# A change to a kernel

A Trainium2 kernel in Tile. Each change is traced through the code before it is run; then its result is given, and at the end why.

## The inputs

From the reference program:

~~~python
D_MODEL = 1024
BATCH = 1
SEQ = 512
DEPTH = 1
DEC_BATCH = 8
DEC_SEQ = 8
PAST_LEN = 4096
PAGE_SIZE = 128
N_MEM = 256
RW_HEAD = 64
RW_WIDTH = D_MODEL
RW_HEADS = RW_WIDTH // RW_HEAD
DECAY_LORA = 64
AAA_LORA = 64
RW_SHIFT = 3 * RW_WIDTH + DECAY_LORA + AAA_LORA
LRU_WIDTH = D_MODEL
LRU_BLOCKS = 16
LRU_BLOCK = LRU_WIDTH // LRU_BLOCKS
CONV_W = 4
LRU_C = 8.0
XA_HEADS = 4
XA_WIDTH = D_MODEL
XA_HEAD = XA_WIDTH // XA_HEADS
N_BRANCH = 3
IN_COLS = RW_SHIFT + RW_WIDTH + 2 * LRU_WIDTH + 2 * XA_WIDTH + N_BRANCH * D_MODEL
NORM_EPS = 1e-6
GN_EPS = 64e-5
L2_EPS = 1e-12
kernel_name = "rwkv7_rglru_xattn_gated_hybrid_step"
_first_inputs = setup_inputs
_narrow_inputs = setup_inputs
~~~

The reference program's inputs, by name, type and shape:

~~~text
x_prompt: float32 [1, 512, 1024]
x_sample: float32 [8, 8, 1024]
mem_prompt: float32 [1, 256, 1024]
state_rwkv: float32 [1, 8, 16, 64, 64]
state_shift: float32 [1, 8, 3200]
state_lru: float32 [1, 8, 1024]
state_conv: float32 [1, 8, 3, 1024]
cache_mem_k: float32 [1, 8, 256, 4, 256]
cache_mem_v: float32 [1, 8, 256, 4, 256]
g_norm: float32 [1, 1024]
w_in: float32 [1, 1024, 11392]
mu_shift: float32 [1, 3200]
w0: float32 [1, 1024]
w_decay: float32 [1, 64, 1024]
a0: float32 [1, 1024]
w_aaa: float32 [1, 64, 1024]
k_k: float32 [1, 1024]
k_a: float32 [1, 1024]
r_k: float32 [1, 16, 64]
gn_g: float32 [1, 1024]
gn_b: float32 [1, 1024]
conv_w: float32 [1, 4, 1024]
conv_b: float32 [1, 1024]
w_rg_a: float32 [1, 16, 64, 64]
b_rg_a: float32 [1, 1024]
w_rg_x: float32 [1, 16, 64, 64]
b_rg_x: float32 [1, 1024]
lru_lambda: float32 [1, 1024]
g_mem: float32 [1, 1024]
w_mem_kv: float32 [1, 1024, 2048]
w_br_a: float32 [1, 1024, 1024]
w_br_b: float32 [1, 1024, 1024]
w_br_c: float32 [1, 1024, 1024]
w_out: float32 [1, 1024, 1024]
g_final: float32 [1024]
~~~

## The kernel

This version passes the check below. Parts that the changes do not touch are left out, as marked.

~~~python
import math
from contextlib import ExitStack
import concourse.bass as bass
import concourse.tile as tile
from concourse import mybir
from concourse._compat import with_exitstack
from concourse.masks import make_identity
F32 = mybir.dt.float32
F32R = mybir.dt.float32r
I32 = mybir.dt.int32
AF = mybir.ActivationFunctionType
ALU = mybir.AluOpType
AX = mybir.AxisListType
PSUM = bass.MemoryType.PSUM
DRAM = bass.MemoryType.DRAM
P = 128
D = 1024
KC = 8
TP = 512
NB = 8
NS = 8
N = TP + NB * NS
HN = N // 2
C = 64
NCH = N // C
HD = 64
NM = 256
XH = 4
XD = 256
NORM_EPS = 1e-6
GN_EPS = 64e-5
L2_EPS = 1e-12
LDC = -0.5 * math.exp(-0.5)
C_U = 0
C_ZA = 3200
C_XB = 4224
C_ZB = 5248
C_Q = 6272
C_ZC = 7296
C_G = 8320
class Kern:
    def __init__(self, ctx, tc, ins, outs):
        self.ctx, self.tc, self.nc = ctx, tc, tc.nc
        self.i, self.o = ins, outs
        nc = self.nc
        self.cst = ctx.enter_context(tc.tile_pool(name="cst", bufs=1, reuse_waits="tile"))
        self.wp = ctx.enter_context(tc.tile_pool(name="wp", bufs=2, reuse_waits="tile"))
        self.psj = ctx.enter_context(tc.tile_pool(name="psj", bufs=2, space=PSUM))
        self.ps = ctx.enter_context(tc.tile_pool(name="ps", bufs=4, space=PSUM))
        self.dq = 0
    def dma(self, out, in_):
        self.nc.sync.dma_start(out, in_)
    def psb(self, name):
        return self.ps.tile([P, 512], F32, tag="ps1", name=name)
    def ps2(self, name):
        return self.psj.tile([P, 1024], F32, tag="psj", name=name)
    def rsqrt(self, pool, y, x, pn, n):
        nc = self.nc
        t = pool.tile([P, n], F32, tag=f"rsq{n}", name="rsq")
        ti = t.bitcast(I32)
        nc.vector.tensor_single_scalar(ti[:pn], x.bitcast(I32), 1, op=ALU.logical_shift_right)
        nc.vector.tensor_scalar(y.bitcast(I32), ti[:pn], -1, 0x5F3759DF, op0=ALU.mult, op1=ALU.add)
        nc.vector.tensor_scalar(x, x, -0.5, None, op0=ALU.mult)
        for _ in range(3):
            nc.vector.tensor_mul(t[:pn], y, y)
            nc.vector.tensor_mul(t[:pn], t[:pn], x)
            nc.vector.scalar_tensor_tensor(y, t[:pn], 1.5, y, op0=ALU.add, op1=ALU.mult)
    def constants(self):
        nc, cst = self.nc, self.cst
        self.ident = cst.tile([P, P], F32, name="ident")
        make_identity(nc, self.ident)
        self.maskc = cst.tile([P, P], F32, name="maskc")
        self.masks = cst.tile([P, P], F32, name="masks")
        with self.tc.tile_pool(name="ctmp", bufs=1, reuse_waits="tile") as tp:
            mb = tp.tile([P, P], F32, name="mb")
# ... lines 76 to 83 left out
            bm = tp.tile([P, 2, 8, 8], F32, name="bm")
            bm2 = tp.tile([P, 2, 8, 8], F32, name="bm2")
# ... lines 86 to 95 left out
            self.bmask = cst.tile([P, 8], F32, name="bmask")
            nc.gpsimd.tensor_copy(self.bmask, bm[:, 0, :, 0])
        self.bm4 = cst.tile([P, 4, 32], F32, name="bm4")
# ... lines 99 to 101 left out
        self.bones = cst.tile([P, P], F32R, name="bones")
# ... lines 103 to 105 left out
        self.bones2 = cst.tile([P, 2], F32, name="bones2")
# ... lines 107 to 109 left out
        self.smask = cst.tile([P, N], F32, name="smask")
# ... lines 111 to 113 left out
    def params(self, tp):
        nc, cst, i = self.nc, self.cst, self.i
        off, srcs = {}, {}
        first = ["g_mem", "g_norm"]
# ... lines 118 to 130 left out
        self.par = cst.tile([P, nt * P], F32, name="par")
        rows = [16] + [min(P, pos - t * P) for t in range(1, nt)]
        raws = [tp.tile([P, P], F32, name=f"praw{t}") for t in range(nt)]
# ... lines 134 to 141 left out
        def fetch(t):
            pt = self.psb(f"pt{t}")
            nc.tensor.transpose(pt[:, :rows[t]], raws[t][:rows[t], :], self.ident[:rows[t], :rows[t]])
            nc.vector.tensor_copy(self.par[:, t * P:t * P + rows[t]], pt[:, :rows[t]])
        self.off = off
        par = self.par
        def pv(nm, j=0, n=1):
            return par[:, off[nm] + j:off[nm] + j + n]
# ... lines 150 to 152 left out
    def derived(self):
        nc, cst, pv = self.nc, self.cst, self.pv
        def der(nm, n):
            return cst.tile([P, n], F32, name=nm)
        self.omu = der("omu", 25)
        nc.vector.tensor_scalar(self.omu, pv("mu_shift", 0, 25), -1.0, 1.0, op0=ALU.mult, op1=ALU.add)
        self.half = der("half", 40)
        for q, nm in enumerate(["w0", "a0", "k_a", "b_rg_a", "b_rg_x"]):
            nc.vector.tensor_scalar(self.half[:, 8 * q:8 * q + 8], pv(nm, 0, 8), 0.5, None, op0=ALU.mult)
        self.w0h, self.a0h, self.kah, self.bah, self.bxh = (self.half[:, 8 * q:8 * q + 8] for q in range(5))
        self.kac = der("kac", 8)
        nc.vector.tensor_scalar(self.kac, self.kah, -1.0, 1.0, op0=ALU.mult, op1=ALU.add)
        self.nkk = der("nkk", 8)
        nc.vector.tensor_scalar(self.nkk, pv("k_k", 0, 8), -1.0, None, op0=ALU.mult)
    def softplus(self):
        nc, pv = self.nc, self.pv
        self.c4 = self.cst.tile([P, 8], F32, name="c4")
        t1 = self.cst.tile([P, 8], F32, name="sp1")
        nc.scalar.activation(t1, pv("lru_lambda", 0, 8), AF.Abs)
        nc.scalar.activation(t1, t1, AF.Exp, scale=-1.0)
        nc.scalar.activation(t1, t1, AF.Ln, bias=1.0)
        nc.vector.tensor_scalar(self.c4, pv("lru_lambda", 0, 8), -1.0, 0.0, op0=ALU.mult, op1=ALU.max)
        nc.vector.tensor_add(self.c4, self.c4, t1)
        nc.vector.tensor_scalar(self.c4, self.c4, -4.0, None, op0=ALU.mult)
    def norm_load(self, tp, src, rows):
        nc = self.nc
        nt = len(src)
        ss = tp.tile([P, nt], F32, name="ss")
        nc.vector.memset(ss, 1.0)
        xs = []
        for t in range(nt):
            x = tp.tile([P, D], F32, name=f"x{t}")
            self.dma(x[:rows[t], :], src[t])
            xs.append(x)
        return xs, ss
    def norm_scale(self, tp, xs, ss, rows):
        nc = self.nc
        nt = len(xs)
        rs = tp.tile([P, nt], F32, name="rs")
        for t in range(nt):
            junk = tp.tile([P, D], F32, tag="junk", name="junk", bufs=1)
            nc.scalar.activation(junk[:rows[t], :], xs[t][:rows[t], :], AF.Square, accum_out=ss[:rows[t], t:t + 1])
        nc.vector.tensor_scalar(ss, ss, 1.0 / D, NORM_EPS, op0=ALU.mult, op1=ALU.add)
        self.rsqrt(tp, rs, ss, P, nt)
        for t in range(nt):
            r = rows[t]
            nc.vector.tensor_scalar(xs[t][:r, :], xs[t][:r, :], rs[:r, t:t + 1], None, op0=ALU.mult)
    def norm_t(self, xs, rows, gname, hi, lo, k):
        nc = self.nc
        tot = sum(rows)
        pt = self.ps2(f"pt{k}")
        c0 = 0
        for x, r in zip(xs, rows):
            nc.tensor.transpose(pt[:, c0:c0 + r], x[:r, k * P:(k + 1) * P], self.ident[:r, :r])
            c0 += r
        g = self.pv(gname, k)
        nc.scalar.activation(hi[:, k, :], pt[:, :tot], AF.Copy, scale=g)
        nc.vector.scalar_tensor_tensor(lo[:, k, :], pt[:, :tot], g, hi[:, k, :].bitcast(F32),
                                       op0=ALU.mult, op1=ALU.subtract)
    def weight(self, w, c0):
        nc = self.nc
        raw = self.wp.tile([P, KC, P], F32, tag="wraw", name="wraw")
        self.dma(raw, w[:, c0:c0 + P].rearrange("(k p) c -> p k c", p=P))
        hi = self.wp.tile([P, KC, P], F32R, tag="whi", name="whi")
        lo = self.wp.tile([P, KC, P], F32R, tag="wlo", name="wlo")
        nc.scalar.copy(hi, raw)
        nc.vector.tensor_sub(lo, raw, hi.bitcast(F32))
        return hi, lo
    def rows_out(self, src, dsts):
        nc = self.nc
        for c0, n, parts in dsts:
            pt = self.psb("ro")
            nc.tensor.transpose(pt[:n, :P], src[:, c0:c0 + n], self.ident)
            rb = self.cst.tile([P, P], F32, tag="rowbuf", name="rowbuf", bufs=2)
            nc.scalar.copy(rb[:n, :], pt[:n, :P])
            for r0, m, d in parts:
                self.dma(d, rb[r0:r0 + m, :])
class Unit:
    def __init__(self, w, c0, x, use, label):
        self.w, self.c0, self.x, self.use, self.label = w, c0, x, use, label
        self.wt = None
class Stream:
    def __init__(self, K):
        self.K = K
        self.first, self.fill = [], []
        self.cur = self.nxt = None
        self.k = 0
        self.done = set()
    def add(self, *units):
        self.first.extend(units)
    def add_fill(self, *units):
        self.fill.extend(units)
    def pick(self):
        if self.first:
            return self.first.pop(0)
        return self.fill.pop(0) if self.fill else None
    def load(self, u):
        if u is not None and u.wt is None:
            u.wt = self.K.weight(u.w, u.c0)
    def step(self):
        K = self.K
# ... lines 254 to 280 left out
        return True
    def go(self, n):
        for _ in range(n):
            if not self.step():
                return
    def until(self, label):
        while label not in self.done:
            assert self.step(), label
def token_ext(t, halo, n=NS):
    pr = t[:, 0:halo + TP]
    sm = t[:, halo + TP:halo + TP + NB * (halo + n)].rearrange("p (b s) -> p b s", s=halo + n)
    return pr, sm
def smp(t):
    return t[:, TP:N].rearrange("p (b s) -> p b s", s=NS)
XE = 3 + TP + NB * (3 + NS)
def spill_units(K, pool):
    nc, w = K.nc, K.i["w_in"][0]
    x = (K.xh, K.xl)
    def tile_():
        return pool.tile([P, XE], F32, tag="flt", name="flt", bufs=2)
    def gate(dst):
        def use(ps):
            t = tile_()[:, 0:N]
            nc.scalar.activation(t, ps, AF.Tanh, scale=0.5)
            K.dma(dst, t)
        return use
    def silu2(dst, src=None):
        def use(ps):
            t = tile_()[:, 0:N]
            nc.scalar.activation(t, ps, AF.Tanh, scale=0.5)
            nc.vector.scalar_tensor_tensor(t, t, 1.0, ps, op0=ALU.add, op1=ALU.mult)
            if src is not None:
                o = tile_()[:, 0:N]
                K.dma(o, src)
                nc.vector.scalar_tensor_tensor(t, t, 0.5, o, op0=ALU.mult, op1=ALU.mult)
            K.dma(dst, t)
        return use
    def conv_in(j):
        def use(ps):
            sc = K.par[:, K.off["state_conv"]:K.off["state_conv"] + 192].rearrange("p (b r j) -> p b r j", b=8, r=3)
            t = tile_()
            xp, xs = token_ext(t, 3)
            nc.gpsimd.memset(xp[:, 0:3], 0.0)
            nc.gpsimd.tensor_copy(xs[:, :, 0:3], sc[:, :, :, j])
            nc.scalar.copy(xp[:, 3:], ps[:, 0:TP])
            nc.scalar.copy(xs[:, :, 3:], smp(ps))
            K.dma(K.xbd[j], t)
        return use
    us = [Unit(w, C_G + D * b + P * j, x, gate(K.gd[b, j]), f"g{b}{j}") for b in (2, 0, 1) for j in range(KC)]
    us += [Unit(w, C_ZC + P * j, x, silu2(K.ocz[j], K.ocd[j]), f"zc{j}") for j in range(KC)]
    us += [Unit(w, C_XB + P * j, x, conv_in(j), f"xb{j}") for j in range(KC)]
    us += [Unit(w, C_ZB + P * j, x, silu2(K.zbd[j]), f"zb{j}") for j in range(KC)]
    return us
def branch_units(K, pool, b, w, oh, ol, place, out=None):
    nc = K.nc
    def mk(j):
        def use(pb):
            t = pool.tile([P, N], F32, tag="gtt", name="gtt", bufs=2)
            K.dma(t, K.gd[b, j])
            m = K.merged[:, j, :]
            if place == "first":
                nc.vector.scalar_tensor_tensor(m, t, 1.0, pb, op0=ALU.add, op1=ALU.mult)
                return
            nc.vector.scalar_tensor_tensor(t, t, 1.0, pb, op0=ALU.add, op1=ALU.mult)
            if place == "mid":
                nc.gpsimd.tensor_add(m, m, t)
            else:
                nc.vector.tensor_add(t, t, m)
                split(nc, out[0][:, j, :], out[1][:, j, :], t, 0.5)
        return Unit(w, P * j, (oh, ol), use, f"br{b}{j}")
    return [mk(j) for j in range(KC)]
def load_split(K, pool, src, oh, ol):
    nc = K.nc
    for k in range(KC):
        t = pool.tile([P, N], F32, tag="oxl", name="oxl", bufs=3)
        K.dma(t, src[k])
        split(nc, oh[:, k, :], ol[:, k, :], t)
def lru_phase(K, o2, then):
    nc, tc, i, pv = K.nc, K.tc, K.i, K.pv
    st = K.st
    lo_st = K.cst.tile([P, 9, 8], F32, name="lru_st")
    cv_st = K.cst.tile([P, 9, 3, 8], F32, name="conv_st")
    with tc.tile_pool(name="lru", bufs=2, reuse_waits="tile") as lp, tc.tile_pool(name="lruc", bufs=1, reuse_waits="tile") as lc:
        wbd = []
        for q, nm in enumerate(("w_rg_a", "w_rg_x")):
            w = lc.tile([P, KC, P], F32, name=f"wbd{q}")
# ... lines 367 to 371 left out
        AE = TP + NB * 9
# ... lines 373 to 375 left out
        def conv(j):
            xe = lp.tile([P, XE], F32, tag="xe", name="xe")
# ... lines 378 to 381 left out
            t = lp.tile([P, XE], F32, tag="cva", name="cva")
            M = XE - 3
# ... lines 384 to 387 left out
            xc = lp.tile([P, N], F32, tag="xc", name="xc")
# ... lines 389 to 392 left out
        def gates(j):
            if j % 4 == 0:
                args[j // 4] = lp.tile([P, 4, N], F32, tag="args", name="args", bufs=1)
# ... lines 396 to 398 left out
            for q, bh in enumerate((K.bah, K.bxh)):
# ... lines 400 to 403 left out
                g = lp.tile([P, N], F32, tag=f"g{q}", name=f"g{q}")
# ... lines 405 to 409 left out
            ae = lp.tile([P, AE], F32, tag="ae", name="ae", bufs=4)
# ... lines 411 to 414 left out
            th = lp.tile([P, AE], F32, tag="th", name="th")[:, 0:N]
# ... lines 416 to 418 left out
            gx = lp.tile([P, N], F32, tag="gx", name="gx", bufs=4)
            nc.vector.scalar_tensor_tensor(gx, gi, 1.0, xc, op0=ALU.add, op1=ALU.mult)
            keep[j] = (ae, gx)
        def scan(j):
            ar = args[j // 4][:, j % 4, :]
            ae, gx = keep[j]
            z2 = lp.tile([P, N], F32, tag="z2", name="z2")
            K.dma(z2, K.zbd[j])
            be = lp.tile([P, AE], F32, tag="th", name="be")
# ... lines 428 to 431 left out
            he = lp.tile([P, XE], F32, tag="cva", name="he")[:, 0:AE]
            nc.vector.tensor_tensor_scan(he, ae, be, 0.0, op0=ALU.mult, op1=ALU.add)
            hp_, hs_ = token_ext(he, 0, 9)
            nc.gpsimd.tensor_copy(lo_st[:, 0, j:j + 1], hp_[:, TP - 1:TP])
            nc.gpsimd.tensor_copy(lo_st[:, 1:9, j:j + 1], hs_[:, :, 8:9])
            o = lp.tile([P, N], F32, tag="g0", name="lo")
            nc.vector.scalar_tensor_tensor(o[:, 0:TP], hp_, 0.5, z2[:, 0:TP], op0=ALU.mult, op1=ALU.mult)
            nc.vector.scalar_tensor_tensor(smp(o), hs_[:, :, 1:9], 0.5, smp(z2), op0=ALU.mult, op1=ALU.mult)
            split(nc, ohl[0][:, j, :], ohl[1][:, j, :], o)
        for j in range(KC):
            conv(j)
            st.go(8 if j < 4 else 4)
            gates(j)
            if j == 0:
                then()
            st.go(8 if j < 4 else 4)
            if j % 4 == 3:
                if j == 3:
                    st.until("br27")
                    ohl = [o2.tile([P, KC, N], F32R, tag=tag, name=tag) for tag in ("oh", "ol")]
                a = args[j // 4]
                nc.scalar.activation(a, a, AF.Sqrt)
                for jj in range(j - 3, j + 1):
                    scan(jj)
                    st.go(3)
    lf = lo_st.rearrange("p a b -> p (a b)")
    K.rows_out(lf, [(0, 72, [(0, 8, K.o["lru_p"].rearrange("a b (j c) -> (a b j) c", c=P)),
# ... lines 459 to 463 left out
    return ohl
def split(nc, hi, lo, src, scale=None):
    if scale is None:
        nc.scalar.copy(hi, src)
        nc.vector.tensor_sub(lo, src, hi.bitcast(F32))
    else:
        nc.scalar.activation(hi, src, AF.Copy, scale=scale)
        nc.vector.scalar_tensor_tensor(lo, src, scale, hi.bitcast(F32), op0=ALU.mult, op1=ALU.subtract)
def memory(K, mh, ml, pool):
    nc, i = K.nc, K.i
    w = i["w_mem_kv"][0]
    nats = {}
    kh, kl = (pool.tile([P, KC, NM], F32R, name=n) for n in ("kh", "kl"))
    vh, vl = (pool.tile([P, 2, D], F32R, name=n) for n in ("vh", "vl"))
    def mk(cb):
        def use(ps):
            kv, c4 = cb // 8, cb % 4
            sb = pool.tile([P, NM], F32, tag="mkv", name="mkv", bufs=2)
            nc.vector.tensor_copy(sb, ps)
            if kv == 0:
                split(nc, kh[:, cb, :], kl[:, cb, :], sb)
            if c4 == 0:
                for mt in range(2):
                    nats[mt] = K.psb("kvn")
            for mt in range(2):
                nc.tensor.transpose(nats[mt][:, P * c4:P * c4 + P], sb[:, P * mt:P * mt + P], K.ident)
            if c4 == 3:
                cc = 512 * (cb % 8 // 4)
                dst = K.o["mem_k_p" if kv == 0 else "mem_v_p"][0, 0].rearrange("m h d -> m (h d)")
                for mt in range(2):
                    nat = pool.tile([P, 512], F32, tag="nat", name="nat", bufs=2)
                    nc.scalar.copy(nat, nats[mt])
                    K.dma(dst[mt * P:(mt + 1) * P, cc:cc + 512], nat)
                    if kv == 1:
                        split(nc, vh[:, mt, cc:cc + 512], vl[:, mt, cc:cc + 512], nat)
        return Unit(w, P * cb, (mh, ml), use, f"kv{cb}")
    return [mk(cb) for cb in range(16)], (kh, kl, vh, vl)
def softmax(K, pool, ps, bufs):
    nc = K.nc
    SC = XD ** -0.5
    mx = pool.tile([P, 4], F32, tag="mx", name="mx", bufs=4)
    nc.vector.tensor_reduce(mx[:, 0:1], ps, axis=AX.X, op=ALU.max)
    nc.vector.tensor_scalar(mx[:, 1:2], mx[:, 0:1], -SC, None, op0=ALU.mult)
    pr = pool.tile([P, NM], F32, tag="pr", name="pr", bufs=bufs)
    nc.scalar.activation(pr, ps, AF.Exp, bias=mx[:, 1:2], scale=SC, accum_out=mx[:, 2:3])
    nc.vector.reciprocal(mx[:, 3:4], mx[:, 2:3])
    nc.vector.tensor_scalar(pr, pr, mx[:, 3:4], None, op0=ALU.mult)
    return pr
def attention(K, xa, xp, kv, more):
    nc, i, st = K.nc, K.i, K.st
    kh, kl, vh, vl = kv
    qs = xa.tile([P, KC, NB * NS], F32, name="qs")
    qp, prs, pT = {}, {}, {}
    def q_unit(j):
        def use(ps):
            h, dc = j // 2, j % 2
            if dc == 0:
                qp[h] = [xa.tile([P, 2, TP], F32R, tag=t, name=t, bufs=2) for t in ("qh", "ql")]
            split(nc, qp[h][0][:, dc, :], qp[h][1][:, dc, :], ps[:, 0:TP])
            nc.scalar.copy(qs[:, j, :], ps[:, TP:N])
        return Unit(i["w_in"][0], C_Q + P * j, (K.xh, K.xl), use, f"q{j}")
    st.add(*[q_unit(j) for j in range(KC)])
    def p_scores(h, n):
        qh, ql = qp[h]
        prs[h] = []
        for tt in range(4):
            ps = K.psb(f"s{h}{tt}")
            for dc in range(2):
                for q, (a, b) in enumerate(((qh, kh), (qh, kl), (ql, kh))):
                    nc.tensor.matmul(ps[:, :NM], a[:, dc, tt * P:(tt + 1) * P], b[:, 2 * h + dc, :],
                                     start=(dc == 0 and q == 0), stop=(dc == 1 and q == 2))
            prs[h].append(softmax(K, xp, ps[:, :NM], 4))
            st.go(n)
    def p_trans(h):
        pth = xp.tile([P, 2, TP], F32R, tag="pth", name="pth")
        ptl = xp.tile([P, 2, TP], F32R, tag="ptl", name="ptl")
        for mt in range(2):
            pt = K.psb(f"pt{h}{mt}")
            for tt in range(4):
                nc.tensor.transpose(pt[:, tt * P:(tt + 1) * P], prs[h][tt][:, mt * P:(mt + 1) * P], K.ident)
            split(nc, pth[:, mt, :], ptl[:, mt, :], pt)
        pT[h] = (pth, ptl)
    def p_out(h):
        pth, ptl = pT[h]
        for dc in range(2):
            po = K.psb(f"o{h}{dc}")
            cc = XD * h + P * dc
            for mt in range(2):
                for q, (a, b) in enumerate(((vh, pth), (vh, ptl), (vl, pth))):
                    nc.tensor.matmul(po, a[:, mt, cc:cc + P], b[:, mt, :],
                                     start=(mt == 0 and q == 0), stop=(mt == 1 and q == 2))
            ob = xp.tile([P, TP], F32, tag="ob", name="ob")
            nc.scalar.copy(ob, po)
            K.dma(K.ocd[2 * h + dc, :, 0:TP], ob)
    psS, psO, pts, qz = {}, {}, {}, {}
    def expand(eng, out, src, n):
        eng.tensor_mul(out, src.unsqueeze(2).to_broadcast([P, n, 4, 32]), K.bm4.unsqueeze(1).to_broadcast([P, n, 4, 32]))
    def rows(src, b, mt):
        t = xp.tile([P, D], F32, tag="kn", name="kn", bufs=5)
        K.dma(t, i[src][0, b, P * mt:P * mt + P].rearrange("p h d -> p (h d)"))
        return t
    def s_keys(g, b):
        if b == 0:
            qz[g] = xp.tile([P, KC, 4, 32], F32, tag="qz", name="qz")
            expand(nc.gpsimd, qz[g], qs[:, :, 32 * g:32 * g + 32], KC)
            psS[g] = K.psb(f"sS{g}")
        kt = xp.tile([P, KC, NM], F32, tag="kt", name="kt", bufs=2)
        for mt in range(2):
            kn = rows("cache_mem_k", 4 * g + b, mt)
            for c in range(2):
                pt = K.psb("skt")
                for u in range(4):
                    nc.tensor.transpose(pt[:, u * P:(u + 1) * P], kn[:, (4 * c + u) * P:(4 * c + u + 1) * P], K.ident)
                dst = kt[:, 4 * c:4 * c + 4, P * mt:P * mt + P]
                src = pt.rearrange("p (a b) -> p a b", b=P)
                if c == 0:
                    nc.scalar.copy(dst, src)
                else:
                    nc.vector.tensor_copy(dst, src)
        for dc in range(2):
            for h in range(XH):
                nc.tensor.matmul(psS[g][32 * h:32 * h + 32, :NM], qz[g][:, 2 * h + dc, b, :], kt[:, 2 * h + dc, :],
                                 start=(b == 0 and dc == 0), stop=(b == 3 and dc == 1), tile_position=(0, 32 * h))
    def s_soft(g):
        pr = softmax(K, xp, psS[g][:, :NM], 4)
        st.go(2)
        pt = K.psb("spt")
        for mt in range(2):
            nc.tensor.transpose(pt[:, mt * P:(mt + 1) * P], pr[:, mt * P:(mt + 1) * P], K.ident)
        pts[g] = xp.tile([P, 2 * XH, 4, 32], F32, tag="pts", name="pts")
        for mt in range(2):
            expand(nc.vector, pts[g][:, XH * mt:XH * mt + XH], pt[:, mt * P:(mt + 1) * P].rearrange("p (h c) -> p h c", c=32), XH)
    def s_values(g, b):
        if b == 0:
            psO[g] = K.psb(f"sO{g}")
        for mt in range(2):
            vn = rows("cache_mem_v", 4 * g + b, mt)
            for h in range(XH):
                nc.tensor.matmul(psO[g][32 * h:32 * h + 32, :XD], pts[g][:, XH * mt + h, b, :], vn[:, XD * h:XD * h + XD],
                                 start=(b == 0 and mt == 0), stop=(b == 3 and mt == 1), tile_position=(0, 32 * h))
    def s_out(g):
        on = xp.tile([P, XD], F32, tag="on", name="on")
        nc.scalar.copy(on, psO[g][:, :XD])
        os_ = xp.tile([P, KC, 32], F32, tag="os", name="os")
        for dc in range(2):
            po = K.psb("sot")
            nc.tensor.transpose(po[:, :P], on[:, dc * P:(dc + 1) * P], K.ident)
            nc.scalar.copy(os_.rearrange("p (h dc) t -> p h dc t", dc=2)[:, :, dc, :], po[:, :P].rearrange("p (h t) -> p h t", t=32))
        K.dma(K.ocd[:, :, TP + 32 * g:TP + 32 * g + 32].rearrange("a p t -> p a t"), os_)
    for h in range(XH):
        st.until(f"q{2 * h + 1}")
        if h == XH - 1:
            st.add_fill(*more)
        p_scores(h, 1)
        st.go(2)
        p_trans(h)
        st.go(3)
        p_out(h)
    for g in range(2):
        for b in range(4):
            s_keys(g, b)
            st.go(3)
        s_soft(g)
        for b in range(4):
            st.go(3)
            s_values(g, b)
        s_out(g)
def rwkv_phase(K):
    nc, tc, i, pv, st = K.nc, K.tc, K.i, K.pv, K.st
    G = 2
    NG = KC // G
    H2 = 2 * NCH
    NQ = 2 * G * H2
    with ExitStack() as es:
        rc = es.enter_context(tc.tile_pool(name="rc", bufs=1, reuse_waits="tile"))
        rg = es.enter_context(tc.tile_pool(name="rg", bufs=G, reuse_waits="tile"))
        rt = es.enter_context(tc.tile_pool(name="rt", bufs=G, reuse_waits="tile"))
        dr = es.enter_context(tc.tile_pool(name="dr", bufs=2, space=DRAM))
        UE = 1 + TP + NB * 9
        PE_ = 8 * 65 + NB * 9
        shst = rc.tile([P, 9, 25], F32, name="shst")
        ue = [rc.tile([P, UE], F32, name=f"ue{q}") for q in range(2)]
        pe2 = rc.tile([P, G, PE_], F32, name="pe")
        pe = [pe2[:, q, :] for q in range(G)]
        rsv = [rc.tile([P, NCH, 2], F32, name=f"rsv{q}") for q in range(G)]
        on2 = rc.tile([P, G, 5, P], F32, name="onat")
        onat = [on2[:, q] for q in range(G)]
        sbd = [rc.tile([P, G, P], F32, name=f"sbd{r}") for r in range(2)]
        sbs = rc.tile([P, NB, P], F32, name="sbs")
# ... lines 653 to 661 left out
        xwh = rc.tile([P, N], F32R, name="xwh")
        xwl = rc.tile([P, N], F32R, name="xwl")
# ... lines 664 to 667 left out
        def u_unit(j, tag, after=None):
            def use(ps):
                dst_full = rt.tile([P, N + C if tag == "v" else N], F32, tag=tag or "k", name=tag or "xwa")
                dst = dst_full[:, 0:N]
                us[j] = dst
                if tag == "v":
                    vp[j] = vt = dst_full
                    nc.gpsimd.memset(vt[:, N:N + C], 0.0)
                e = ue[cnt[0] % 2]
                cnt[0] += 1
                ep, es_ = token_ext(e, 1)
                nc.scalar.copy(ep[:, 1:], ps[:, 0:TP])
                nc.scalar.copy(es_[:, :, 1:], smp(ps))
                s0 = K.par[:, K.off["state_shift"]:K.off["state_shift"] + 200].rearrange("p (b j) -> p b j", j=25)
                nc.gpsimd.tensor_copy(es_[:, :, 0:1], s0[:, :, j:j + 1])
                nc.gpsimd.tensor_copy(shst[:, 0, j:j + 1], ep[:, TP:TP + 1])
                nc.gpsimd.tensor_copy(shst[:, 1:9, j:j + 1], es_[:, :, NS:NS + 1])
                nc.scalar.activation(dst, ps, AF.Copy, scale=K.omu[:, j:j + 1])
                mu = pv("mu_shift", j)
                nc.vector.scalar_tensor_tensor(dst[:, 0:TP], ep[:, 0:TP], mu, dst[:, 0:TP], op0=ALU.mult, op1=ALU.add)
                nc.vector.scalar_tensor_tensor(smp(dst), es_[:, :, 0:NS], mu, smp(dst), op0=ALU.mult, op1=ALU.add)
                if tag is None:
                    nc.scalar.activation(dst[0:64, :], dst[0:64, :], AF.Tanh)
                    split(nc, xwh, xwl, dst)
            return Unit(w_in, C_U + P * j, x, use, f"u{j}")
        def group_units(g):
            out = []
            for tag, base in (("k", 8), ("r", 0), ("v", 16)):
                for p in range(G * g, G * g + G):
                    out.append(u_unit(base + p, tag))
            return out
        def chk(t):
            return t.rearrange("p (c t) -> p c t", t=C)
        class Pair:
            pass
        def prep_a(o):
            p, q = o.p, o.q
            o.k, o.r, o.v, o.vp = us[8 + p], us[p], us[16 + p], vp[16 + p]
            tw = rt.tile([P, N], F32, tag="tw", name="tw")
            ta = rt.tile([P, N], F32, tag="ta", name="ta")
            wl = rt.tile([P, P], F32, tag="wl", name="wl")
            for lo_, nm in ((0, "w_decay"), (64, "w_aaa")):
                K.dma(wl[lo_:lo_ + 64, :], i[nm][0][:, P * p:P * p + P])
            wlh = rt.tile([P, P], F32R, tag="wlh", name="wlh")
            wll = rt.tile([P, P], F32R, tag="wll", name="wll")
            split(nc, wlh, wll, wl)
            for lo_, dst, bias in ((0, tw, K.w0h), (64, ta, K.a0h)):
                for s in range(2):
                    pl = K.psb("lora")[:, 0:HN]
                    cs = slice(HN * s, HN * s + HN)
                    for n3, (a, b) in enumerate(((wlh, xwh), (wlh, xwl), (wll, xwh))):
                        nc.tensor.matmul(pl, a[lo_:lo_ + 64, :], b[lo_:lo_ + 64, cs], start=(n3 == 0), stop=(n3 == 2))
                    nc.scalar.activation(dst[:, cs], pl, AF.Tanh, bias=bias[:, p:p + 1], scale=0.5)
            nc.gpsimd.tensor_scalar(tw, tw, LDC, LDC, op0=ALU.mult, op1=ALU.add)
            lc = rt.tile([P, N], F32, tag="lc", name="lc")
            nc.vector.tensor_tensor_scan(lc, K.smask, tw, 0.0, op0=ALU.mult, op1=ALU.add)
            Pe = pe[q]
            o.Pp = Pe[:, 0:520].rearrange("p (c t) -> p c t", t=65)
            o.Ps = Pe[:, 520:592].rearrange("p (c t) -> p c t", t=9)
            nc.scalar.activation(o.Pp[:, :, 1:], lc[:, 0:TP].rearrange("p (c t) -> p c t", t=C), AF.Exp)
            nc.scalar.activation(o.Ps[:, :, 1:], smp(lc), AF.Exp)
            nc.scalar.activation(tw, lc, AF.Exp, scale=-1.0)
            nc.scalar.activation(lc, o.k, AF.Copy, scale=K.nkk[:, p:p + 1])
            sq = rt.tile([P, N], F32, tag="sq", name="sq")
            nc.scalar.activation(sq, lc, AF.Square)
            o.pinv, o.zn, o.ta, o.sq = tw, lc, ta, sq
        def prep_b(o):
            p, q = o.p, o.q
            pr_ = K.psb("rs")
            for c in range(NCH):
                nc.tensor.matmul(pr_[64:128, 2 * c:2 * c + 2], o.sq[:, C * c:C * c + C], K.bones2, start=True, stop=True)
            rvf = rsv[q][64:128].rearrange("p c h -> p (c h)")
            nc.vector.tensor_scalar(rvf, pr_[64:128, 0:18], -2.0, -2.0 * L2_EPS, op0=ALU.mult, op1=ALU.add)
            nc.vector.reciprocal(rvf, rvf)
            BK = o.BK = rg.tile([P, NCH, 2, C], F32, tag="BK", name="BK")
            ZR = o.ZR = rg.tile([P, NCH, 2, C], F32, tag="ZR", name="ZR")
            zn, ta, sq = o.zn, o.ta, o.sq
            nc.vector.tensor_mul(ZR[:, 0:8, 0, :], chk(zn)[:, 0:8, :], o.Pp[:, :, 0:C])
            nc.vector.tensor_mul(ZR[:, 8, 0, :].rearrange("p (b s) -> p b s", s=NS), smp(zn), o.Ps[:, :, 0:NS])
            nc.gpsimd.tensor_mul(ZR[:, 0:8, 1, :], chk(o.r)[:, 0:8, :], o.Pp[:, :, 1:])
            nc.gpsimd.tensor_mul(ZR[:, 8, 1, :].rearrange("p (b s) -> p b s", s=NS), smp(o.r), o.Ps[:, :, 1:])
            nc.vector.scalar_tensor_tensor(sq, ta, 1.0, zn, op0=ALU.add, op1=ALU.mult)
            nc.vector.tensor_mul(BK[:, :, 1, :], chk(sq), chk(o.pinv))
            nc.scalar.activation(ta, ta, AF.Identity, scale=K.kah[:, p:p + 1], bias=K.kac[:, p:p + 1])
            nc.vector.tensor_mul(o.k, o.k, ta)
            nc.gpsimd.tensor_mul(BK[:, :, 0, :], chk(o.k), chk(o.pinv))
            nc.gpsimd.tensor_mul(ta, o.r, o.k)
            o.bon = rg.tile([P, N], F32, tag="bon", name="bon")
        def bonus(o):
            hi = rt.tile([P, N], F32R, tag="tw", name="bonh")
            lo = rt.tile([P, N], F32R, tag="lc", name="bonl")
            split(nc, hi, lo, o.ta, pv("r_k", o.p))
            for s in range(2):
                cs = slice(HN * s, HN * s + HN)
                pb = K.psb("bon")[:, 0:HN]
                nc.tensor.matmul(pb, K.bones, hi[:, cs], start=True, stop=False)
                nc.tensor.matmul(pb, K.bones, lo[:, cs], start=False, stop=True)
                nc.vector.tensor_mul(o.bon[:, cs], pb, o.v[:, cs])
        def prep_c(o):
            q, BK, ZR = o.q, o.BK, o.ZR
            rv = rsv[q]
            UV = o.UV = UV2[0][:, q]
            BKn = o.BKn = rg.tile([P, NCH, P], F32, tag="BKn", name="BKn")
# ... lines 771 to 786 left out
            M1 = o.M1 = rg.tile([P, H2, P], F32, tag="M1", name="M1")
# ... lines 788 to 799 left out
        def invert(prs):
            d1 = dr.tile([NQ, 32, 32], F32, tag="d1", name="d1")
# ... lines 802 to 806 left out
            X = rg.tile([P, NCH, 2, C], F32, tag="BK", name="X").rearrange("p a b c -> p (a b c)")
            Xf = X[0:NQ, 0:1024]
            X = Xf.rearrange("p (a b) -> p a b", b=32)
            K.dma(X, d1)
            tmp = rt.tile([P, N], F32, tag="sq", name="Xt")[0:NQ, 0:256]
# ... lines 812 to 818 left out
            XT = rg.tile([P, NCH, 2, C], F32, tag="BK", name="XT").rearrange("p a b c -> p (a b c)")
            XT = XT[0:G * H2, 0:1024].rearrange("p (a b) -> p a b", b=32)
            nc.vector.tensor_copy(XT, X[0:G * H2].rearrange("p a b -> p b a"))
            d2 = dr.tile([NQ, 32, 32], F32, tag="d2", name="d2")
            d3 = dr.tile([G * H2, 32, 32], F32, tag="d3", name="d3")
            K.dma(d3, XT)
            K.dma(d2, X)
            for o in prs:
                o.xz = rt.tile([P, 640], F32, tag="xz", name="xz")[:, 0:32 * H2].rearrange("p (a b) -> p a b", b=32)
                K.dma(o.xz[64:96], d3[o.q * H2:(o.q + 1) * H2].rearrange("q s t -> s q t"))
                for blk in (1, 0):
                    q0 = (blk * G + o.q) * H2
                    K.dma(o.M1[64 + 32 * blk:96 + 32 * blk, :, 32 * blk:32 * blk + 32],
                          d2[q0:q0 + H2].rearrange("q s t -> s q t"))
        def invert2(prs):
            for g0 in (0, 9):
                for o in prs:
                    pz = K.psb("z1")
                    for g in range(g0, g0 + 9):
                        nc.tensor.matmul(pz[96:128, 32 * (g - g0):32 * (g - g0) + 32], o.M1[64:96, g, 32:64],
                                         o.xz[64:96, g, :], start=True, stop=True, tile_position=(64, 96))
                    nc.scalar.copy(o.xz[96:128, g0:g0 + 9, :].rearrange("p a b -> p (a b)"), pz[96:128, 0:288])
                for o in prs:
                    pw = K.psb("w12")
                    for g in range(g0, g0 + 9):
                        nc.tensor.matmul(pw[64:96, 32 * (g - g0):32 * (g - g0) + 32], o.xz[96:128, g, :],
                                         o.M1[96:128, g, 32:64], start=True, stop=True, tile_position=(96, 64))
                    nc.scalar.copy(o.M1[64:96, g0:g0 + 9, 32:64], pw[64:96, 0:288].rearrange("p (a b) -> p a b", b=32))
        def solve(os, c, inter):
# ... lines 848 to 855 left out
            rh = rt.tile([P, G * P], F32, tag="rh", name="rh", bufs=1)
# ... lines 857 to 865 left out
        def outs(os, c, inter):
# ... lines 867 to 876 left out
            nc.scalar.copy(on2[ob:ob + 64, q:q + m, c // 2, :],
                           pO[ob:ob + 64, 0:P * m].rearrange("p (n v) -> p n v", v=P))
        def chain(os, c):
            cur, nxt = sbd[(c + 1) % 2], sbd[c % 2]
            def inter(o, out, w):
                if c == 0:
                    return True
                nc.tensor.matmul(out, o.ZR[:, c, w, :], cur[:, o.q, :], start=True, stop=False, skip_group_check=True,
                                 tile_position=(0, out.base_partition()))
                return False
            if c > 0:
                nc.gpsimd.tensor_mul(nxt, cur, pe2[:, :, 65 * c + C:65 * c + C + 1].to_broadcast([P, G, P]))
            solve(os, c, inter)
            pS = K.psb("dS")
            for o in os:
                for h in range(2):
                    hs = slice(C * h, C * h + C)
                    nc.tensor.matmul(pS[hs, C * o.q:C * o.q + C], o.BKn[:, c, hs], o.UV[:, c, hs], start=True, stop=True,
                                     tile_position=(0, 64 * h))
            pS3 = pS[:, 0:G * C].rearrange("p (q v) -> p q v", v=C)
            for h in range(2):
                a = slice(64 * h, 64 * h + 64)
                if c == 0:
                    nc.vector.tensor_copy(nxt[a, :, a], pS3[a])
                else:
                    nc.vector.tensor_add(nxt[a, :, a], pS3[a], nxt[a, :, a])
            outs(os, c, inter)
            for o in os:
                o.cur = nxt[:, o.q, :]
        def state_out(o):
            pt = K.psb("Sf")
            nc.tensor.transpose(pt[:, 0:P], o.cur, K.ident)
            sf = rt.tile([P, P], F32, tag="wl", name="sf")
            nc.scalar.copy(sf, pt[:, 0:P])
            for h in range(2):
                K.dma(K.o["rwkv_p"][0, 0, 2 * o.p + h], sf[64 * h:64 * h + 64, 64 * h:64 * h + 64])
        def big(name):
            return rg.tile([P, NCH, 2, C], F32, tag="BK", name=name).rearrange("p a b c -> p (a b c)")[:, 0:NB * P].rearrange(
                "p (b c) -> p b c", c=P)
        def sample_a(o):
# ... lines 917 to 927 left out
            s1 = o.s1 = rt.tile([P, NB, 64], F32, tag="s1", name="s1", bufs=1)
            nc.vector.tensor_copy(s1.rearrange("p b v -> p (b v)"), pt)
            nc.gpsimd.tensor_mul(s1, s1, o.Ps[:, :, 8:9].to_broadcast([P, NB, 64]))
            o.zx = zx = rt.tile([P, N], F32, tag="sq", name="zx")[:, 0:512].rearrange("p (w g b t) -> p w g b t", w=2, g=2, b=4)
# ... lines 932 to 935 left out
            def inter8(o, out, w):
                cb = out.base_partition()
                for b4 in range(4):
                    for g in range(2):
                        nc.tensor.matmul(out[32 * g:32 * g + 32], o.zx[:, w, g, b4, :], sbs[:, 4 * g + b4, :], start=(b4 == 0),
                                         stop=False, skip_group_check=True, tile_position=(0, cb + 32 * g))
                return False
# ... lines 943 to 947 left out
        def sample_c(o):
# ... lines 949 to 957 left out
            for b2 in range(4):
                nc.tensor.transpose(po[:, P * b2:P * b2 + P], s1[:, 2 * b2:2 * b2 + 2, :].rearrange("p a b -> p (a b)"), K.ident)
            nc.scalar.copy(so.rearrange("p b c -> p (b c)"), po)
            for h in range(2):
                dst = K.o["rwkv_s"][0, :, 2 * o.p + h].rearrange("(a two) v k -> two v a k", two=2)
                for b2 in range(2):
                    K.dma(dst[b2], so[64 * b2:64 * b2 + 64, :, 64 * h:64 * h + 64])
        def gn_a(o):
            On = onat[o.q]
            stt = rt.tile([P, 30], F32, tag="gst", name="gst")
# ... lines 968 to 971 left out
            og2 = rt.tile([P, 640], F32, tag="xz", name="og2").rearrange("p (a b) -> p a b", b=64)
# ... lines 973 to 977 left out
        def gn_b(o):
            On = onat[o.q]
            oT = rt.tile([P, 640], F32, tag="xz", name="oT")[:, 0:N]
# ... lines 981 to 989 left out
            nc.gpsimd.tensor_add(oT, oT, o.bon)
            st.until(f"za{o.p}")
            nc.vector.scalar_tensor_tensor(oT, oT, 0.5, za[o.p], op0=ALU.mult, op1=ALU.mult)
            K.dma(K.oad[o.p], oT)
        za = {}
        UV2 = [None]
        def za_unit(p):
            def use(ps):
                t = rt.tile([P, N], F32, tag="tza", name="tza")
                nc.scalar.activation(t, ps, AF.Tanh, scale=0.5)
                nc.vector.scalar_tensor_tensor(t, t, 1.0, ps, op0=ALU.add, op1=ALU.mult)
                za[p] = t
            return Unit(w_in, C_ZA + P * p, x, use, f"za{p}")
        st.add(u_unit(24, None))
        st.add(*group_units(0))
        def pairs(g):
            prs = []
            for q in range(G):
                o = Pair()
                o.p, o.q, o.cur = G * g + q, q, None
                prs.append(o)
            for o in prs:
                st.until(f"u{16 + o.p}")
            return prs
        prs = pairs(0)
        for o in prs:
            prep_a(o)
            st.go(4)
        for g in range(NG):
            print('FILL group',g,len(st.fill),len(st.first))
            for o in prs:
                prep_b(o)
                st.go(6)
            UV2[0] = rg.tile([P, G, NCH, P], F32, tag="UV", name="UV", bufs=1)
            for o in prs:
                prep_c(o)
                st.go(3)
            invert(prs)
            for o in prs:
                bonus(o)
            st.go(45)
            invert2(prs)
            if g + 1 < NG:
                st.add(*group_units(g + 1))
            print('FILL chain',g,len(st.fill),len(st.first))
            for c in range(8):
                chain(prs, c)
                st.go(6)
                if c in (1, 4):
                    sample_a(prs[c // 4])
                if c in (2, 5):
                    sample_b(prs[c // 4])
                if c in (3, 6):
                    sample_c(prs[c // 4])
            st.add(*[za_unit(o.p) for o in prs])
            nxt = pairs(g + 1) if g + 1 < NG else []
            for o in prs:
                state_out(o)
                gn_a(o)
            for o in nxt:
                prep_a(o)
                st.go(4)
            for o in prs:
                gn_b(o)
            prs = nxt
        ss = K.o["shift_s"].rearrange("a b (j c) -> (a b j) c", c=P)
        K.rows_out(shst.rearrange("p a b -> p (a b)"),
                   [(0, 125, [(0, 25, K.o["shift_p"].rearrange("a b (j c) -> (a b j) c", c=P)), (25, 100, ss[0:100])]),
                    (125, 100, [(0, 100, ss[100:200])])])
def final(K, mh, ml, fp):
    nc, tc, i = K.nc, K.tc, K.i
    w = i["w_out"][0]
    W = 256
    NW = D // W
    rows = [P] * 4 + [64]
    ss = fp.tile([P, 5, NW + 2], F32, name="fss")
    for p in range(NW):
        c0 = W * p
        wh = fp.tile([P, KC, W], F32R, tag="woh", name="woh", bufs=2)
        wl = fp.tile([P, KC, W], F32R, tag="wol", name="wol", bufs=2)
        for cq in range(2):
            raw = K.wp.tile([P, KC, P], F32, tag="wraw", name="wraw")
            cs = slice(P * cq, P * cq + P)
            K.dma(raw, w[:, c0 + P * cq:c0 + P * cq + P].rearrange("(k p) c -> p k c", p=P))
            nc.scalar.copy(wh[:, :, cs], raw)
            nc.vector.tensor_sub(wl[:, :, cs], raw, wh[:, :, cs].bitcast(F32))
        for t in range(5):
# ... lines 1077 to 1084 left out
            junk = fp.tile([P, W], F32, tag="fj", name="fj", bufs=2)
            nc.scalar.activation(junk[:r, :], x, AF.Square, accum_out=ss[:r, t, p:p + 1])
            nc.gpsimd.tensor_mul(x, x, K.gf[:r, c0:c0 + W])
            if p == NW - 1:
                sa, sb = ss[:r, t, NW:NW + 1], ss[:r, t, NW + 1:NW + 2]
                nc.vector.tensor_reduce(sa, ss[:r, t, 0:NW], axis=AX.X, op=ALU.add)
                nc.vector.tensor_scalar(sa, sa, 1.0 / D, NORM_EPS, op0=ALU.mult, op1=ALU.add)
                K.rsqrt(fp, sb, sa, r, 1)
                y = K.xr[t][:r, :]
                nc.scalar.activation(y, y, AF.Copy, scale=sb)
# ... lines 1095 to 1097 left out
def hybrid_step(ctx: ExitStack, tc: tile.TileContext, ins, outs):
    nc = tc.nc
    K = Kern(ctx, tc, ins, outs)
    st = K.st = Stream(K)
    def pool(stack, name, bufs=1, **kw):
        return stack.enter_context(tc.tile_pool(name=name, bufs=bufs, reuse_waits="tile", **kw))
    dp = ctx.enter_context(tc.tile_pool(name="dsc", bufs=1, space=DRAM))
    K.oad = dp.tile([KC, P, N], F32, name="oad")
    K.ocd = dp.tile([KC, P, N], F32, name="ocd")
    K.ocz = dp.tile([KC, P, N], F32, name="ocz")
    K.gd = dp.tile([3, KC, P, N], F32, name="gd")
    K.xbd = dp.tile([KC, P, XE], F32, name="xbd")
    K.zbd = dp.tile([KC, P, N], F32, name="zbd")
    xstack = ExitStack()
    xa = pool(xstack, "xt", side="right")
    K.xh = xa.tile([P, KC, N], F32R, name="xh")
    K.xl = xa.tile([P, KC, N], F32R, name="xl")
    K.constants()
    fp = pool(ctx, "flp")
    with ExitStack() as es:
        mp = pool(es, "mem")
        mem, xp = ins["mem_prompt"][0], ins["x_prompt"][0]
        rm, rx = [P] * 2, [P] * 4 + [64]
        with ExitStack() as e2:
            npl = pool(e2, "nrm")
            npx = pool(e2, "nrx")
            mx, ms = K.norm_load(npl, [mem[0:128], mem[128:256]], rm)
            K.params(pool(e2, "praw"))
            xx, xss = K.norm_load(npx, [xp[t * P:(t + 1) * P, :] for t in range(4)] +
                                  [ins["x_sample"].rearrange("b s d -> (b s) d")], rx)
            mh = mp.tile([P, KC, NM], F32R, name="mh")
            ml = mp.tile([P, KC, NM], F32R, name="ml")
            K.norm_scale(npl, mx, ms, rm)
            for k in range(KC):
                K.norm_t(mx, rm, "g_mem", mh, ml, k)
            units, kv = memory(K, mh, ml, mp)
            st.add(*units)
            K.norm_scale(npx, xx, xss, rx)
            st.go(32)
            K.fetch()
            K.derived()
            for k in range(KC):
                K.norm_t(xx, rx, "g_norm", K.xh, K.xl, k)
                st.go(8)
        attention(K, mp, pool(es, "xs"), kv, spill_units(K, fp))
    K.softplus()
    rwkv_phase(K)
    for j in range(KC):
        st.until(f"zc{j}")
    print('FILL end',len(st.fill),len(st.first))
    K.merged = pool(ctx, "mg").tile([P, KC, N], F32, name="merged")
    o2 = pool(ctx, "o2", bufs=2)
    def operand():
        return [o2.tile([P, KC, N], F32R, tag=tag, name=tag) for tag in ("oh", "ol")]
    oc, oa = operand(), operand()
    load_split(K, o2, K.ocz, *oc)
    for j in range(KC):
        st.until(f"zb{j}")
    xstack.close()
    st.add(*branch_units(K, o2, 2, ins["w_br_c"][0], *oc, "first"))
    st.add(*branch_units(K, o2, 0, ins["w_br_a"][0], *oa, "mid"))
    ob = lru_phase(K, o2, lambda: load_split(K, o2, K.oad, *oa))
    st.until("br07")
    mhl = operand()
    st.add(*branch_units(K, o2, 1, ins["w_br_b"][0], *ob, "last", mhl))
    with ExitStack() as es:
        fp = pool(es, "fin")
        K.xr = [fp.tile([P, D], F32, name=f"xr{t}") for t in range(5)]
        for t in range(4):
            K.dma(K.xr[t], ins["x_prompt"][0, t * P:(t + 1) * P, :])
        K.dma(K.xr[4][0:64], ins["x_sample"].rearrange("b s d -> (b s) d"))
        K.gf = fp.tile([P, D], F32, name="gf")
        K.dma(K.gf, ins["g_final"].unsqueeze(0).to_broadcast([P, D]))
        st.until("br17")
        final(K, *mhl, fp)
_INS = ["x_prompt", "x_sample", "mem_prompt", "state_rwkv", "state_shift", "state_lru", "state_conv", "cache_mem_k",
        "cache_mem_v", "g_norm", "w_in", "mu_shift", "w0", "w_decay", "a0", "w_aaa", "k_k", "k_a", "r_k", "gn_g", "gn_b",
        "conv_w", "conv_b", "w_rg_a", "b_rg_a", "w_rg_x", "b_rg_x", "lru_lambda", "g_mem", "w_mem_kv", "w_br_a", "w_br_b",
        "w_br_c", "w_out", "g_final"]
_OUTS = [("y_prompt", (1, 512, 1024)), ("y_sample", (8, 8, 1024)), ("rwkv_p", (1, 1, 16, 64, 64)),
# ... lines 1178 to 1180 left out
def kernel(**inputs):
# ... lines 1182 to 1188 left out
    for name in _INS:
        a = _np.ascontiguousarray(inputs[name])
        arrays[f"in_{name}"] = a
        ins[name] = nc.dram_tensor(f"in_{name}", a.shape, _mybir.dt.from_np(a.dtype), kind="ExternalInput").ap()
    for name, shape in _OUTS:
        outs[name] = nc.dram_tensor(f"out_{name}", shape, _mybir.dt.float32, kind="ExternalOutput").ap()
# ... lines 1195 to 1199 left out
~~~

## The check

Each version is built for the chip and then run in the instruction-level simulator with its race detector on. The run must end, and the outputs must be finite and agree with the reference within bounds. A version can fail by a data race, a semaphore race, a deadlock, NaN or inf, wrong values, a read of memory that it has not written, or a refusal by the build. The simulator fills memory that was never written with NaN and refuses most reads of bytes that still belong to an earlier tile. Tile gives a tile its slot at its first write; tiles of one tag take their slots in the order in which the code first writes them, while other ready work may be reordered; a deadlock over slots is found when the kernel is built. The race detector takes semaphore waits and drains, with what follows from them, as order. Queue order serves between TensorE's matmuls and transposes, except in the row-tile case below; on another engine it does not order a compute instruction's write after an earlier compute instruction's read, whatever the distance. It also counts as data races, when nothing orders them, two engines on one PSUM bank and 32-partition quadrant, reads included; two matmuls from different row tiles of one tiling mode into one bank and quadrant; and two Pool instructions in which different Q7 cores both read or both write the same 16 partitions, the cores being counted from each operand's start partition. A wait on an engine's compute instruction covers its earlier compute instructions. Most reads of SBUF or PSUM bytes last written under another tensor's name are refused, padding included.

## Change 1, to the kernel above

~~~diff
--- before.py
+++ after.py
@@ -509,22 +509,20 @@
     nc.vector.reciprocal(mx[:, 3:4], mx[:, 2:3])
     nc.vector.tensor_scalar(pr, pr, mx[:, 3:4], None, op0=ALU.mult)
     return pr
-def attention(K, xa, xp, kv, more):
+def attention(K, xa, xp, kv, v_units, more):
     nc, i, st = K.nc, K.i, K.st
     kh, kl, vh, vl = kv
     qs = xa.tile([P, KC, NB * NS], F32, name="qs")
-    qp, prs, pT = {}, {}, {}
+    qf = xa.tile([P, KC, TP], F32, name="qf")
+    prs, pT = {}, {}
     def q_unit(j):
         def use(ps):
-            h, dc = j // 2, j % 2
-            if dc == 0:
-                qp[h] = [xa.tile([P, 2, TP], F32R, tag=t, name=t, bufs=2) for t in ("qh", "ql")]
-            split(nc, qp[h][0][:, dc, :], qp[h][1][:, dc, :], ps[:, 0:TP])
             nc.scalar.copy(qs[:, j, :], ps[:, TP:N])
+            nc.scalar.copy(qf[:, j, :], ps[:, 0:TP])
         return Unit(i["w_in"][0], C_Q + P * j, (K.xh, K.xl), use, f"q{j}")
-    st.add(*[q_unit(j) for j in range(KC)])
     def p_scores(h, n):
-        qh, ql = qp[h]
+        qh, ql = (xp.tile([P, 2, TP], F32R, tag=t, name=t) for t in ("qh", "ql"))
+        split(nc, qh, ql, qf[:, 2 * h:2 * h + 2, :])
         prs[h] = []
         for tt in range(4):
             ps = K.psb(f"s{h}{tt}")
@@ -559,7 +557,7 @@
     def expand(eng, out, src, n):
         eng.tensor_mul(out, src.unsqueeze(2).to_broadcast([P, n, 4, 32]), K.bm4.unsqueeze(1).to_broadcast([P, n, 4, 32]))
     def rows(src, b, mt):
-        t = xp.tile([P, D], F32, tag="kn", name="kn", bufs=5)
+        t = xp.tile([P, D], F32, tag="kn", name="kn", bufs=3)
         K.dma(t, i[src][0, b, P * mt:P * mt + P].rearrange("p h d -> p (h d)"))
         return t
     def s_keys(g, b):
@@ -610,24 +608,48 @@
             nc.tensor.transpose(po[:, :P], on[:, dc * P:(dc + 1) * P], K.ident)
             nc.scalar.copy(os_.rearrange("p (h dc) t -> p h dc t", dc=2)[:, :, dc, :], po[:, :P].rearrange("p (h t) -> p h t", t=32))
         K.dma(K.ocd[:, :, TP + 32 * g:TP + 32 * g + 32].rearrange("a p t -> p a t"), os_)
-    for h in range(XH):
-        st.until(f"q{2 * h + 1}")
-        if h == XH - 1:
-            st.add_fill(*more)
-        p_scores(h, 1)
-        st.go(2)
-        p_trans(h)
-        st.go(3)
-        p_out(h)
-    for g in range(2):
-        for b in range(4):
-            s_keys(g, b)
-            st.go(3)
-        s_soft(g)
-        for b in range(4):
-            st.go(3)
-            s_values(g, b)
-        s_out(g)
+    st.add(*[q_unit(j) for j in range(KC)])
+    st.add(*v_units)
+    st.add_fill(*more)
+    st.until(f"q{KC - 1}")
+    for b in range(4):
+        s_keys(0, b)
+        st.go(6)
+    p_scores(0, 2)
+    s_soft(0)
+    st.go(4)
+    s_values(0, 0)
+    st.go(4)
+    p_trans(0)
+    st.until("kv15")
+    s_values(0, 1)
+    p_out(0)
+    p_scores(1, 0)
+    s_values(0, 2)
+    st.go(1)
+    p_trans(1)
+    s_values(0, 3)
+    p_out(1)
+    s_out(0)
+    s_keys(1, 0)
+    p_scores(2, 0)
+    s_keys(1, 1)
+    st.go(1)
+    p_trans(2)
+    s_keys(1, 2)
+    p_out(2)
+    s_keys(1, 3)
+    s_soft(1)
+    p_scores(3, 0)
+    s_values(1, 0)
+    st.go(1)
+    p_trans(3)
+    s_values(1, 1)
+    p_out(3)
+    for b in (2, 3):
+        st.go(1)
+        s_values(1, b)
+    s_out(1)
 def rwkv_phase(K):
     nc, tc, i, pv, st = K.nc, K.tc, K.i, K.pv, K.st
     G = 2
@@ -1016,7 +1038,6 @@
             prep_a(o)
             st.go(4)
         for g in range(NG):
-            print('FILL group',g,len(st.fill),len(st.first))
             for o in prs:
                 prep_b(o)
                 st.go(6)
@@ -1031,7 +1052,6 @@
             invert2(prs)
             if g + 1 < NG:
                 st.add(*group_units(g + 1))
-            print('FILL chain',g,len(st.fill),len(st.first))
             for c in range(8):
                 chain(prs, c)
                 st.go(6)
@@ -1131,20 +1151,19 @@
             for k in range(KC):
                 K.norm_t(mx, rm, "g_mem", mh, ml, k)
             units, kv = memory(K, mh, ml, mp)
-            st.add(*units)
+            st.add(*units[0:8])
             K.norm_scale(npx, xx, xss, rx)
-            st.go(32)
+            st.go(24)
             K.fetch()
             K.derived()
             for k in range(KC):
                 K.norm_t(xx, rx, "g_norm", K.xh, K.xl, k)
-                st.go(8)
-        attention(K, mp, pool(es, "xs"), kv, spill_units(K, fp))
+                st.go(5)
+        attention(K, mp, pool(es, "xs"), kv, units[8:], spill_units(K, fp))
     K.softplus()
     rwkv_phase(K)
     for j in range(KC):
         st.until(f"zc{j}")
-    print('FILL end',len(st.fill),len(st.first))
     K.merged = pool(ctx, "mg").tile([P, KC, N], F32, name="merged")
     o2 = pool(ctx, "o2", bufs=2)
     def operand():
~~~

### Trace

1. The diff, hunk by hunk.
 - `attention` gains `v_units`. `qf` ([P, 8, 512] F32) joins `xa`, which is pool `mem`. The `qh`/`ql` pairs with `bufs=2` leave `xa`, and `q_unit` now copies PSUM to `qs` and `qf`.
 - `p_scores` makes `qh`/`ql` in `xp` (pool `xs`, bufs 1) and splits them from `qf`.
 - Tag `kn` goes from 5 slots to 3.
 - The body of `attention` is rescheduled, with head work and sample work interleaved; `until("kv15")` is added and the fill units are added earlier.
 - Three prints go.
 - `hybrid_step` gives the stream `units[0:8]` first, with `go(24)` and eight `go(5)`, and hands `units[8:]` to `attention`.

2. Space. In `mem`, `qf` adds 8*512*4 = 16384 bytes per partition. The removed `qh` and `ql` took 2 tags * 2 slots * 4096 = 16384. In `xs`, `qh` and `ql` add 2 * 4096 = 8192, and `kn` loses 2 * 4096 = 8192. Both pools keep their totals, so space closes.

3. Operands. `nc.scalar.copy(qf[:, j, :], ps[:, 0:TP])` is ScalarE reading PSUM and writing SBUF, which the Trainium skill's PSUM page permits. The `split` runs on ScalarE and VectorE, from SBUF to SBUF. The first read of `qf[:, 2h:2h+2, :]` follows `st.until(f"q{KC - 1}")`, so all eight slices are written by code that precedes it. Closed.

4. Are `kh` and `kl` complete before `p_scores(0, 2)`? `memory` writes them in kv0 to kv7, which are the units of `units[0:8]`. These were added to `first` ahead of the q units, and `pick` pops index 0. When q7 is done they are done. The body of `step` is left out, but the list order is printed. Closed.

5. Are `vh` and `vl` complete before `p_out(0)`? kv8 to kv15 write them, and `st.until("kv15")` stands before `p_out(0)`. `s_values` reads `cache_mem_v` only. Closed.

6. Can a fill unit read `K.ocd` too early? `silu2(K.ocz[j], K.ocd[j])` belongs to the zc units, behind 24 gate units. Between `until("kv15")` and `s_out(1)` the steps are 1 + 1 + 2 (inside `s_soft(1)`) + 1 + 1 + 1 = 7. Before that, `first` still supplies v units. Steps per unit stand in the left-out part of `step`, but seven steps cannot pass 24 units unless a step is more than three units. The zc units therefore come after `attention` has traced its `ocd` writes.

7. Can the stream run empty between kv7 and the q units? It was given 24 + 40 = 64 steps. A restart from empty also occurs in the unchanged code: `until(f"zb{j}")` drains the last fill unit before `st.add(*branch_units(...))`. How `step` restarts is left out; the same path is used, and nothing printed contradicts it.

8. PSUM slots of tag `ps1`, four in all. The `nats` pair is held from c4 = 0 to c4 = 3, taking 2. `psS[0]` is held from `s_keys(0, 0)` to the softmax in `s_soft(0)`, taking 1. The transient `skt` takes 1. That makes 4, and it fits. Later `psO[0]` takes the place of `psS[0]`, and `s_out(0)` precedes `s_keys(1, 0)`. At `K.fetch()` a `nats` pair may be open, leaving two slots for `pt{t}`. By count alone this tag does not block.

9. SBUF slots of tag `pr`, whose count the diff leaves alone. `softmax` has `pr = pool.tile([P, NM], F32, tag="pr", name="pr", bufs=bufs)`. Both callers pass 4: `softmax(K, xp, ps[:, :NM], 4)` and `softmax(K, xp, psS[g][:, :NM], 4)`. Both pass pool `xp`, so one tag of four slots serves both.
 By hand over the new order:
 - `p_scores(0, 2)` makes pr1 to pr4 for tt = 0 to 3 and keeps them in `prs[0]`. Their last readers are the transposes in `p_trans(0)`, which read every one for mt = 0 and mt = 1.
 - `s_soft(0)` follows at once and makes pr5, first written by `nc.scalar.activation(pr, ps, AF.Exp, ...)`. All four slots are held.
 - `p_trans(0)` comes only after `s_soft(0)`, `st.go(4)`, `s_values(0, 0)` and `st.go(4)`.
 In the earlier order `p_trans(h)` stood between `p_scores(h)` and every other softmax, so at most four were live.

10. Can the scheduler move the transposes of `p_trans(0)` ahead so that pr1 is freed for pr5? Their operands pr1 to pr4 are ready, but their destination is `pt = K.psb(f"pt{h}{mt}")`, a tile of tag `ps1`. Tiles of one tag are first written in code order. `s_soft(0)` has `pt = K.psb("spt")` earlier in that tag. The first write of `spt` is the transpose of `pr[:, mt * P:(mt + 1) * P]`, with pr = pr5. So:
 - pr5's first write needs a slot from pr1 to pr4;
 - that slot needs the transposes of `p_trans(0)`;
 - those need the `pt00` tile to be first written, after `spt`;
 - `spt` needs pr5.
 The cycle is closed. `psO[0]` and the v units' `nats` tiles also stand between `spt` and `pt00` in `ps1`, and they change nothing. A free PSUM bank does not help, since the order within the tag blocks and not the count.

11. The other places with the same shape. `s_soft(1)` runs after `p_trans(2)` and before `p_scores(3, 0)`. pr of head 2 are released by `p_trans(2)`, so its pr has a slot, and `p_scores(3, 0)` needs four slots of which one returns when `spt` of g = 1 is transposed, earlier in code. That is fine. `p_scores(1, 0)` follows `p_trans(0)`, and `p_scores(2, 0)` follows `p_trans(1)`.
 `mx` has four slots, but each is finished within its own softmax. `kn` with 3 slots: each `kn` is read by the transposes or matmuls right after its DMA, so three suffice. `qh`/`ql` with one slot: head h's matmuls precede head h+1's `split` in code.

12. Weighing. Space, data order and PSUM counts close. The `pr` cycle in steps 9 and 10 needs no particular timing: four slots, five live tiles, and a release that lies behind the fifth tile in the `ps1` order. It is met while the instructions are scheduled, in the build, before any output exists. The forecast is a deadlock over slots at `s_soft(0)`.

Verdict before the run: it deadlocks (chance of passing: 4 in 100).

### Result

The version deadlocked.

~~~text
DeadlockException: Deadlock detected!
Tile kn_1732 (needed by I-1733, InstDMACopy from kernel.py::52) is waiting for a slot of tag 'kn' (without tag= or offset=, a tile's tag is its name) of pool 'xs' (bufs=3); all of that tag's slots are held by kn_1571, kn_1577, kn_1726.
Tile pr_1535 (needed by I-1536, InstActivation from kernel.py::508) is waiting for a slot of tag 'pr' (without tag= or offset=, a tile's tag is its name) of pool 'xs' (bufs=4); all of that tag's slots are held by pr_1441, pr_1468, pr_1488, pr_1508.
Tile qh_1941 (needed by I-1943, InstTensorCopy from kernel.py::467) is waiting for a slot of tag 'qh' (without tag= or offset=, a tile's tag is its name) of pool 'xs' (bufs=1); all of that tag's slots are held by qh_1758.
Tile mkv_1677 (needed by I-1678, InstTensorCopy from kernel.py::482) is waiting for a slot of tag 'mkv' (without tag= or offset=, a tile's tag is its name) of pool 'mem' (bufs=2); all of that tag's slots are held by mkv_1589, mkv_1642.
Tile g20_1830 (needed by I-1837, InstMatmult from kernel.py::273) is waiting for a slot of tag 'psj' of pool 'psj' (bufs=2); all of that tag's slots are held by kv14_1646, kv15_1681.
Tile whi_2410 (needed by I-2412, InstTensorCopy from kernel.py::218) is waiting for a slot of tag 'whi' (without tag= or offset=, a tile's tag is its name) of pool 'wp' (bufs=2); all of that tag's slots are held by whi_1684, whi_1833.
Tile wraw_2533 (needed by I-2534, InstDMACopy from kernel.py::52) is waiting for a slot of tag 'wraw' (without tag= or offset=, a tile's tag is its name) of pool 'wp' (bufs=2); all of that tag's slots are held by wraw_2408, wraw_2466.
If the tiles on a line above must be live at the same time, raise bufs= for their tag or give some of them another tag.
  line 1214, in kernel: with _tile.TileContext(nc) as tc:
~~~

## Trying a fix

Steps 9 and 10 found this fault: pr_1535 is the fifth tile, from s_soft(0), and pr_1441, pr_1468, pr_1488 and pr_1508 are head 0's four. Tracing p_trans(0) before s_soft(0) releases them first and costs no SBUF, which bufs=5 would.

~~~diff
--- before.py
+++ after.py
@@ -617,9 +617,9 @@
         st.go(6)
     p_scores(0, 2)
+    p_trans(0)
     s_soft(0)
     st.go(4)
     s_values(0, 0)
     st.go(4)
-    p_trans(0)
     st.until("kv15")
     s_values(0, 1)
~~~

The head 0 transposes now precede spt in ps1, so they free a pr slot before the fifth tile needs it. In ps1, psS[0], a nats pair and one transient make four, which fits. The later softmax calls already follow their p_trans. SBUF totals stay unchanged. The remaining risk is a slot cycle or stream fault that the first deadlock hid in left-out lines; the waits on kn, qh, mkv and psj look like consequences. Chance of passing: 86 in 100.

The patched version passed the check.

The run confirms that head 0's transposes ahead of `s_soft(0)` close the slot cycle, and that no second deadlock, race or wrong value lay behind it in the check; the patched version was not run on a chip. The patch cures the fault. It gives up only the place of `p_trans(0)` after the first sample values; the rest of the interleaving stays. A fifth `pr` slot, untested, would keep that place if space allowed.

## Why change 1 failed

The rule that decides the case is Tile's: tiles of one tag are first written in code order. The shortage of `pr` slots is in the message, while the link through `ps1`, where `pt00` must follow `spt`, is read from the code. Before the change, each head's `p_trans(h)` came before any other softmax, so the request for a new `pr` never stood ahead of the instructions that free one.

On a chip. The build stops while the instructions are being ordered, so no program exists and nothing reaches a chip.

The trace in hindsight. Steps 9 and 10 decided it, and they hold.

Step 8 names only `skt` as the transient of `ps1`. The tiles of `p_scores`, `p_trans` and `p_out` also take banks of that tag, but each is released by its own readers and takes the transient's place, so the count of 4 stands. No line of the message waits for a slot of `ps1`.

Steps 6 and 7 leaned on the left-out part of `step`. The patched version keeps the space, the unit lists and `kn` at 3, and its pass bears out the conclusions of steps 2, 6 and 7 and the `kn` count of step 11.

To carry over. When calls that share a pool tag are reordered, count the tiles of that tag still unread at each new request, and check whether the instruction that frees one must itself wait behind the request, through its data or, as here, through another tag's first-write order.
